# A change to a kernel

A Trainium2 kernel in raw Bass. Each change is traced through the code before it is run; then its result is given, and at the end why.

## The inputs

From the reference program:

~~~python
D_MODEL = 1024
BATCH = 1
SEQ = 256
DEPTH = 2
HEAD_DIM = 64
N_HEADS = D_MODEL // HEAD_DIM
D_MIX = N_HEADS * HEAD_DIM
H_A = N_HEADS // 2
H_B = N_HEADS - H_A
H_C = N_HEADS // 2
H_D = N_HEADS - H_C
D_FF = 256 * ((8 * D_MODEL + 3 * 256 - 1) // (3 * 256))
FFN_RES_WEIGHT = 0.5
Q_BLOCK = 128
MOBA_BLOCK = 256
MOBA_TOPK = 3
MOBA_Q_BLOCK = 64
DILATED_BRANCHES = ((128, 1), (512, 4), (2048, 16))
ROPE_THETA = 10000.0
RMS_EPS = 1e-6
N_EVEN = (DEPTH + 1) // 2
N_ODD = DEPTH // 2
DEPTH_2 = 1
NORM_EPS = 1e-6
PLE_DIM = 256
RW_HEADS = 8
RW_HEAD_DIM = 64
RW_WIDTH = RW_HEADS * RW_HEAD_DIM
RW_DECAY_LORA = 64
RW_ICLR_LORA = 64
RW_GATE_LORA = 128
RW_GN_EPS = 64e-5
RW_COLS = 3 * RW_WIDTH + 2 * RW_DECAY_LORA + 2 * RW_ICLR_LORA + RW_GATE_LORA
MLA_HEADS = 8
MLA_NOPE_DIM = 64
MLA_ROPE_DIM = 32
MLA_V_DIM = 64
MLA_QK_DIM = MLA_NOPE_DIM + MLA_ROPE_DIM
MLA_Q_RANK = 256
MLA_KV_RANK = 128
MLA_COLS = MLA_Q_RANK + MLA_KV_RANK + MLA_ROPE_DIM
N_BRANCHES = 2
def setup_inputs(seed=0):
    out = dict(first_inputs(seed))
    for name, value in second_inputs(seed + 1).items():
        if name != "x":
            out[name + "_2"] = value
    return out
def setup_inputs(seed=0):
    import zlib
    import numpy as np
    out = dict(_drawn_inputs(seed))
    spreads = {}
    factors = {'norm_ffn1': 2.891,
     'g_q_b': 7.936,
     'g_k_b': 8.0,
     'b_f': 3.716,
     'g_q_c': 6.557,
     'g_k_c': 6.888,
     'g_q_d': 8.0,
     'g_k_d': 8.0,
     'norm_ffn2': 3.442,
     'rw_w2_2': 64.0,
     'rw_a0_2': 3.967,
     'rw_k_k_2': 28.072,
     'rw_k_a_2': 8.646,
     'rw_gn_w_2': 26.584,
     'rw_gn_b_2': 64.0,
     'mla_g_qa_2': 8.0,
     'mla_g_kva_2': 5.497,
     'g_ple_2': 63.96,
     'rw_r_k_2': 5.367,
     'g_ffn_2': 8.0,
     'peer_u_2': 2.873}
    for name, (base, spread) in spreads.items():
        noise = np.random.default_rng([zlib.crc32(name.encode()), seed]).standard_normal(out[name].shape)
        drawn = base * np.exp(spread * noise) if base else spread * noise
        out[name] = __import__('jax').numpy.asarray(drawn.astype(out[name].dtype))
    for name, factor in factors.items():
        out[name] = (out[name] * factor).astype(out[name].dtype)
    return out
~~~

## The kernel

This version passes the check below. Parts that the changes do not touch are left out, as marked.

~~~python
from contextlib import ExitStack
import concourse.bass as bass
import numpy as np
from concourse import mybir
F32 = mybir.dt.float32
U32 = mybir.dt.uint32
F32R = mybir.dt.float32r
I32 = mybir.dt.int32
ACT = mybir.ActivationFunctionType
ALU = mybir.AluOpType
AX = mybir.AxisListType
P = 128
T = 256
D = 1024
KC = D // P
HD = 64
# ... lines 17 to 20 left out
N_KEYS = 128
# ... lines 22 to 35 left out
CON = {}
# ... lines 37 to 42 left out
    CON[_name] = _n
    _n += _w
NCON = _n
NFIRST = CON["ident"]
def constants():
# ... lines 48 to 52 left out
    row, col = i[:, None], i[None, :]
# ... lines 54 to 92 left out
    put("count", np.tile(np.arange(16)[None, :], (P, 1)))
# ... lines 94 to 97 left out
    for name, at in VEC.items():
# ... lines 99 to 106 left out
def build(nc, A, out):
    ctx = ExitStack()
    with ctx:
        sb = lambda name, shape, dt=F32: ctx.enter_context(nc.sbuf_tensor(name + "_sb", shape, dt))
# ... lines 111 to 113 left out
        xn = sb("xn", [P, KC, T])
        sq_at = nc.sbuf_base
        sq = sb("sq", [P, KC, T])
        RING = 6
        ring = sb("ring", [P, RING, 2048])
        con = sb("con", [P, NCON])
# ... lines 120 to 124 left out
        small = sb("small", [P, 256])
# ... lines 126 to 128 left out
        bank = [ctx.enter_context(nc.psum_tensor(f"bank{b}", [P, 512], F32)) for b in range(8)]
        def view(at, *shape, dt=None):
            n = int(np.prod(shape))
            assert at + n <= ARENA
            v = arena[:, at : at + n]
            if dt is not None:
                v = v.bitcast(dt)
            names = "abcde"[: len(shape)]
            if len(shape) == 1:
                return v
            return v.rearrange(f"p ({' '.join(names)}) -> p {' '.join(names)}", **{n_: s for n_, s in zip(names[1:], shape[1:])})
        C = lambda name, w, off=0: con[:, CON[name] + off : CON[name] + off + w]
        V = lambda name, c=0: vec[:, VEC[name] + c : VEC[name] + c + 1]
        ident = C("ident", P)
# ... lines 143 to 153 left out
        def S(name):
            if name not in named:
                named[name] = sem(name)
            return named[name]
        SCALE = {0: 0.125, 1: 0.125, 2: 96.0 ** -0.5}
# ... lines 159 to 185 left out
        fill_of, fills = {}, [0] * 8
        def plan(label, b):
            fills[b] += 1
            assert label not in fill_of, label
            fill_of[label] = (b, fills[b])
        def fill_begin(pe, label):
            b, n = fill_of[label]
            if n > 1:
                pe.wait_ge(free[b], n - 1)
            return bank[b]
        def fill_end(ins, label):
            ins.then_inc(full[fill_of[label][0]], 1)
        def take(eng, label):
            b, n = fill_of[label]
            eng.wait_ge(full[b], n)
            return bank[b]
        def give(ins, label):
            ins.then_inc(free[fill_of[label][0]], 1)
        def emptied(eng, label):
            b, n = fill_of[label]
            eng.wait_ge(free[b], n)
# ... lines 207 to 209 left out
            def link(self, eng, ins):
                ins.then_inc(self.s, 1)
                self.n += 1
                eng.wait_ge(self.s, self.n)
        at = {}
# ... lines 215 to 234 left out
        slot = lambda k, *shape: ring[:, k % RING, 0 : int(np.prod(shape))].rearrange("p (k n) -> p k n", k=shape[0])
# ... lines 236 to 259 left out
        MX, NM, RS, RI = (small[:, 128 + 6 * j : 134 + 6 * j] for j in range(4))
# ... lines 261 to 345 left out
        TNTT = [view(UNIT + 2048 * u + 1536, 2, 2, P) for u in range(4)]
        SSC = small[:, 16:24]
        REF = small[:, 24:40].rearrange("p (a c) -> p a c", c=2)
        XX = [view(26368 + 128 * u, P) for u in range(4)]
        UU = [view(26880 + 128 * u, P) for u in range(4)]
        ST = view(1024, 8, P)
        LORA = [view(8960, 512), view(9472, 512), view(27648, 512)]
        MG = view(9984, 8, T)
# ... lines 354 to 388 stand in the diff
        plan_norm(0)
        plan_norm(1)
        plan_layer(0)
        plan_norm(2)
# ... lines 393 to 455 left out
        for m in range(8):
            plan(("br", 1, m), 4 + m % 4)
        for m in range(8):
            plan(("br", 0, m), m % 4)
# ... lines 460 to 475 stand in the diff
        for m in range(8):
            plan(("pg", m), m % 4)
        plan_norm(9)
        def residual_done(eng, n, pairs=range(4)):
            for m in pairs:
                if n in (1, 3, 4, 6, 9):
                    eng.wait_ge(x_ready, 4 * {1: 0, 3: 1, 4: 2, 6: 3, 9: 4}[n] + m + 1)
                elif n:
                    emptied(eng, {2: ("y", 0, m), 5: ("y", 1, m), 7: ("y", 2, m), 8: ("back", m)}[n])
        block = ctx.enter_context(nc.Block())
        @block.sync
        def _(sp):
# ... lines 488 to 545 left out
            for m in range(4):
                sp.wait_ge(xn_ready, KC * 9 + 2 * m + 2)
                sp.dma_start(rows(out)[:, 2 * m : 2 * m + 2, :], xn[:, 2 * m : 2 * m + 2, :]).then_inc(S("stored"), 16)
            sp.wait_ge(S("stored"), 4 * 16)
        @block.tensor
        def _(pe):
            owed = [0]
            owed_pairs = [0]
            def mm(dst, lhsT, rhs, start, stop_, loose=False):
                return pe.matmul(dst, lhsT, rhs, start=start, stop=stop_, skip_group_check=loose)
            def mm3(dst, w_hi, w_lo, x_hi, x_lo, start, stop_, loose=False):
                first = mm(dst, w_hi, x_hi, start, False, loose)
                mm(dst, w_lo, x_hi, False, False, loose)
                return first, mm(dst, w_hi, x_lo, False, stop_, loose)
            def release(ins):
                assert not (owed[0] and owed_pairs[0])
                for n, who in ((owed, slot_free), (owed_pairs, pair_used)):
                    if n[0]:
                        ins.then_inc(who, n[0])
                        n[0] = 0
            def have(k, i=0):
                pe.wait_ge(slot_loaded[k % RING], 16 * (k // RING + 1) + 16 * i)
# ... lines 568 to 576 left out
            def ffn(f, n):
# ... lines 578 to 598 left out
                def down(c, i):
# ... lines 600 to 605 left out
                    for m in range(KC):
                        cols = slice(m * P, (m + 1) * P)
                        first, ins = mm3(bank[m // 2][:, (m % 2) * T : (m % 2 + 1) * T], hi[:, cols], lo[:, cols],
# ... lines 609 to 710 left out
            def layer(l):
                if l == 0:
                    pe.wait_ge(S("masks_loaded"), 16)
                first = 4 * l
# ... lines 715 to 790 left out
            def gates(first, last):
                for m in range(first, last):
                    k = at["gates"] + m // 2
                    if m % 2 == 0:
                        have(k)
                    b = fill_begin(pe, ("gate", m))
                    for kk in range(KC):
                        ins = mm(b[:, 0:T], slot(k, KC, 256)[:, kk, (m % 2) * P : (m % 2 + 1) * P], xn[:, kk, :], kk == 0, kk == KC - 1)
                        if kk == 0:
                            release(ins)
                    fill_end(ins, ("gate", m))
                    owed[0] += m % 2
# ... lines 803 to 848 left out
            def recurrence():
# ... lines 850 to 868 left out
                for j in range(4):
                    c, half = j // 2, j % 2
# ... lines 871 to 970 left out
            def branches_out():
                for pair in range(4):
                    emptied(pe, ("o", 2, pair))
                for branch, src in ((1, YM), (0, YR)):
                    if branch == 0:
                        pe.wait_ge(S("y_rw_ready"), 2)
                    for m in range(8):
# ... lines 978 to 981 left out
                        for kk in range(4):
                            ins = mm(b[:, 0:T], slot(k, 4, 512)[:, kk, (m % 4) * P : (m % 4 + 1) * P], src[:, kk, :], kk == 0, kk == 3)
                            if kk == 0:
                                release(ins)
                        fill_end(ins, ("br", branch, m))
                        if m % 4 == 3:
                            owed[0] += 1
                out_product(2, lambda kk: pe.wait_ge(S("merged"), kk + 1), MG)
            def experts():
                def scores(h):
                    b = fill_begin(pe, ("sc", h))
                    emptied(pe, ("pq", 2 * h))
                    emptied(pe, ("pq", 2 * h + 1))
# ... lines 995 to 1004 stand in the diff
                        b = fill_begin(pe, ("pq", 2 * h + c))
                        for kk in range(KC):
                            if h + c == 0:
                                pe.wait_ge(xn_ready, KC * 7 + kk + 1)
                            ins = mm(b[:, 0:T], slot(k, KC, 256)[:, kk, c * P : (c + 1) * P], xn[:, kk, :], kk == 0, kk == KC - 1)
                            if kk == 0:
# ... lines 1011 to 1046 stand in the diff
                    if m % 2 == 0:
                        have(k)
                    b = fill_begin(pe, ("pg", m))
                    for kk in range(KC):
                        if m == 0:
                            pe.wait_ge(xn_ready, KC * 8 + kk + 1)
                        ins = mm(b[:, 0:T], slot(k, KC, 256)[:, kk, (m % 2) * P : (m % 2 + 1) * P], xn[:, kk, :], kk == 0, kk == KC - 1)
# ... lines 1054 to 1073 left out
        def _(act):
            chain = Chain(act_done)
            act.dma_start(xT[:, :, :], rows(A["xT"])).then_inc(loaded_x, 16)
            act.dma_start(con[:, 0:NFIRST], A["con"][:, 0:NFIRST]).then_inc(loaded_c, 16)
            act.dma_start(vec[:, :], A["vec"]).then_inc(loaded_v, 16)
# ... lines 1079 to 1081 left out
            def high(f, kind, g, i=0):
# ... lines 1083 to 1087 left out
                act.activation(whi(kind, g), ring[:, k % RING, :], ACT.Copy).then_inc(hi_ready, 1)
            def high_qkv(l, s):
# ... lines 1090 to 1093 left out
                act.activation(qhi(s), ring[:, k % RING, :], ACT.Copy).then_inc(hi_ready, 1)
            def norm(n):
# ... lines 1096 to 1104 left out
                for m in range(4):
                    residual_done(act, n, [m])
                    act.activation(sq[:, 2 * m : 2 * m + 2, :], xT[:, 2 * m : 2 * m + 2, :], ACT.Square).then_inc(sq_ready, 1)
# ... lines 1108 to 1111 left out
                if n <= 5:
                    for k in range(KC):
                        act.wait_ge(S("xraw_ready"), KC * n + k + 1)
                        act.activation(xh[:, k, :], sq[:, k, :], ACT.Copy).then_inc(xh_ready, 1)
            def ffn(f):
# ... lines 1117 to 1121 left out
                if f == 0:
                    act.dma_start(con[:, NFIRST:NCON], A["con"][:, NFIRST:NCON]).then_inc(S("masks_loaded"), 16)
                    act.dma_start(WF, rows(A["w_in_cd"][0])[:, :, 3 * D : 3 * D + 8]).then_inc(S("wf_loaded"), 16)
                    act.dma_start(small[0:8, 40:41], A["b_f"].rearrange("a n -> n a")).then_inc(S("bf_loaded"), 16)
                act.preload_act_table(ACT.Silu)
                def chunk(c, i=0):
                    act.wait_ge(gu_ready, base + c + 1 + 4 * i)
                    act.activation(sgate[:, c % 2, :], bank[4 + c % 2][:, 0:T], ACT.Silu).then_inc(silu_ready, 1)
                    act.wait_ge(hraw_ready, base + c + 1 + 4 * i)
                    act.activation(HH[:, c % 2, :], hT[:, c % 2, :], ACT.Copy).then_inc(hh_ready, 1)
# ... lines 1132 to 1140 left out
            def soft(l, n, both):
                base = unit_base[l]
                sm, pr, ptb = (None, PR2, PT2) if both else (SM, PR, PT)
                for t in range(n + 2):
                    if t < n:
                        act.wait_ge(S("max_ready"), base + t + 1)
                        src = take(act, ("s", l, t)) if both else sm[t % 2]
                        for qb, (a, w) in enumerate(((0, T), (T, T)) if both else ((0, P), (P, T))):
                            c = 2 * (t % 3) + qb
                            ins = act.activation(pr[t % 3][:, a : a + w], src[:, a : a + w], ACT.Exp,
                                                 bias=NM[:, c : c + 1], scale=SCALE[l], accum_out=RS[:, c : c + 1])
# ... lines 1152 to 1160 left out
            def layer(l):
# ... lines 1162 to 1166 left out
                first, n = 4 * l, len(qk_pairs[l])
                def roots(i):
                    b = take(act, ("hssq", l, i))
                    if i >= 2:
                        act.wait_ge(S("hn_ready"), first + i - 1)
# ... lines 1172 to 1191 left out
                if l == 1:
# ... lines 1193 to 1196 left out
                    act.activation(FG[0:8, 0, :], FG[0:8, 0, :], ACT.Ln, bias=C("one", 1)[0:8, :]).then_inc(S("fln_ready"), 1)
                else:
                    for t in range(8 + 1):
                        if t < 8:
# ... lines 1201 to 1205 left out
                            act.activation(zl, zl, ACT.Ln, bias=C("one", 1)).then_inc(S("ln_ready"), 1)
# ... lines 1207 to 1211 left out
            def second_in():
                act.preload_act_table(ACT.Sigmoid)
                residual_done(act, 6)
                act.dma_start(LORA[0], A["rw_w2_2"][0].rearrange("d l n -> (d l) n")).then_inc(S("lora_loaded"), 16)
                act.dma_start(LORA[1], A["rw_a2_2"][0].rearrange("d l n -> (d l) n")).then_inc(S("lora_loaded"), 16)
                act.dma_start(LORA[2], A["rw_g2_2"][0]).then_inc(S("lora_loaded"), 16)
# ... lines 1218 to 1228 left out
            def gates(first, last):
                for m in range(first, last):
                    b = take(act, ("gate", m))
                    give(act.activation(GATES[:, m, :], b[:, 0:T], ACT.Copy), ("gate", m))
# ... lines 1233 to 1252 left out
            def recurrence():
# ... lines 1254 to 1257 left out
                for d in range(2):
                    for hp in range(4):
                        j = 4 * d + hp
                        b = take(act, ("lw", d, hp))
                        give(act.activation(CF[:, j, :, :].rearrange("p a b -> p (a b)"), b[:, 0:T], ACT.Sigmoid,
                                            bias=V("rw_w0_2", j)), ("lw", d, hp))
# ... lines 1264 to 1270 left out
                act.activation(sq[:, 0:4, :], KK, ACT.Square).then_inc(S("kksq_ready"), 1)
                for j in range(2):
                    emptied(act, ("kkss", j))
                act.activation(sq[:, 4:8, :], sq[:, 4:8, :], ACT.Sqrt).then_inc(S("kkstd_ready"), 1)
                act.preload_act_table(ACT.Exp)
                act.wait_ge(S("decay_ready"), 1)
                for d, (q, q_in, s) in enumerate(((CF, CE, 1.0), (CE, CF, -1.0))):
                    js = slice(4 * d, 4 * d + 4)
                    act.activation(BT[:, js, :, :], q[:, js, :, :], ACT.Exp, scale=-s).then_inc(S("expd_ready"), 1)
                    act.activation(AR[:, js, :, 0, :], q_in[:, js, :, :], ACT.Exp, scale=s).then_inc(S("expd_ready"), 1)
                    act.activation(AR[:, js, :, 1, :], q[:, js, :, :], ACT.Exp, scale=s).then_inc(S("expd_ready"), 1)
                act.activation(SSC, SSC, ACT.Exp).then_inc(S("carry_ready"), 1)
# ... lines 1283 to 1286 left out
                for w in range(4):
# ... lines 1288 to 1294 left out
                    for u in range(4):
                        b = take(act, ("U", w, u))
                        give(act.activation(UU[u], b[:, 0:P], ACT.Copy), ("U", w, u))
                for j in range(2):
                    emptied(act, ("gmean", j))
                act.activation(sq[:, 0:4, :], YR, ACT.Square).then_inc(S("ysq_ready"), 1)
                for j in range(2):
                    b = take(act, ("gvar", j))
                    give(act.activation(sq[:, 4 + 2 * j : 6 + 2 * j, :].rearrange("p a b -> p (a b)"), b[:, 0:512], ACT.Sqrt,
                                        bias=eps(1), scale=1.0 / HD), ("gvar", j))
                for m in range(8):
                    b = take(act, ("br", 1, m))
                    give(act.activation(MT[:, m, :], b[:, 0:T], ACT.Copy), ("br", 1, m))
# ... lines 1308 to 1336 stand in the diff
                    b = take(act, ("pg", m))
                    give(act.activation(view(4096 + T * m, T), b[:, 0:T], ACT.Sigmoid), ("pg", m))
            for l in range(2):
                norm(3 * l)
                ffn(2 * l)
# ... lines 1342 to 1355 left out
        def _(dve):
# ... lines 1357 to 1361 left out
            def low(f, kind, g, i=0):
                k = at["ffn", f] + place(kind, g)
                dve.wait_ge(hi_ready, SPLIT0["ffn", f] + place(kind, g) + 1 + 6 * i)
                dve.tensor_tensor(wlo(kind, g), ring[:, k % RING, :], whi(kind, g), ALU.subtract).then_inc(split_ready, 1)
            def low_qkv(l, s):
                k = at["qkv", l] + s
                dve.wait_ge(hi_ready, SPLIT0["qkv", l] + s + 1)
                dve.tensor_tensor(qlo(s), ring[:, k % RING, :], qhi(s), ALU.subtract).then_inc(split_ready, 1)
            def norm(n):
# ... lines 1371 to 1380 left out
                for k in range(KC + (2 if split else 0)):
# ... lines 1382 to 1384 left out
                    if split and k >= 2:
                        dve.wait_ge(xh_ready, KC * n + k - 1)
                        dve.tensor_tensor(xl[:, k - 2, :], sq[:, k - 2, :], xh[:, k - 2, :], ALU.subtract).then_inc(xn_ready, 1)
                if f is not None:
                    low(f, "up", 0)
            def ffn(f):
# ... lines 1391 to 1393 left out
                def chunk(c, i=0):
# ... lines 1395 to 1400 left out
                    dve.tensor_tensor(HL[:, c % 2, :], hT[:, c % 2, :], HH[:, c % 2, :], ALU.subtract).then_inc(h_ready, 1)
# ... lines 1402 to 1410 left out
                for m in range(4):
                    dve.wait_ge(y_ready, 4 * f + m + 1)
                    xs = xT[:, 2 * m : 2 * m + 2, :].rearrange("p a b -> p (a b)")
                    dve.scalar_tensor_tensor(out=xs, in0=bank[m][:, :], scalar=0.5, in1=xs, op0=ALU.mult,
                                             op1=ALU.add).then_inc(x_ready, 1)
# ... lines 1416 to 1455 left out
            def layer(l):
# ... lines 1457 to 1467 left out
                def turn(i):
# ... lines 1469 to 1471 left out
                    table = lambda name: C(name, T).unsqueeze(1).broadcast_to([P, 2, T])
# ... lines 1473 to 1512 left out
                causal = lambda t: C("causal", 384)
# ... lines 1514 to 1575 left out
            def recurrence():
# ... lines 1577 to 1591 left out
                dve.tensor_tensor(SSC, CF[:, :, 0, P - 1], REF[:, :, 1], ALU.add).then_inc(S("decay_ready"), 1)
# ... lines 1593 to 1634 left out
                for w, (d, c) in enumerate(WAVES):
# ... lines 1636 to 1642 left out
                    for l in range(7):
                        for u in range(4):
# ... lines 1645 to 1650 left out
                            else:
                                b = take(dve, ("TT", w, l, u))
                                half = TNTT[u].rearrange("p a e t -> p (a e t)")
# ... lines 1654 to 1691 left out
            def branches_out():
# ... lines 1693 to 1696 left out
                for m in range(8):
# ... lines 1698 to 1700 left out
                    dve.tensor_tensor(MG[:, m, :], MG[:, m, :], MT[:, m, :], ALU.add).then_inc(S("merged"), 1)
# ... lines 1702 to 1715 left out
            def best_keys(tb, heads):
                lists = [2 * h + c for h in heads for c in range(2)]
                top16([SC[tb][:, m, :] for m in lists], [SCR[:, j, :] for j in range(len(lists))],
                      [TV[:, tb, m, :] for m in lists], [TI[:, tb, m, :] for m in lists])
            def best_sums(tb, heads):
                n, hs = len(heads), slice(heads[0], heads[-1] + 1)
                tv = TV[:, tb, :, :].rearrange("p (h c) k -> p h c k", c=2)
                link(dve.tensor_tensor(CAND[:, 0:n, :].rearrange("p h (a b) -> p h a b", a=16),
# ... lines 1724 to 1823 stand in the diff
                    emptied(dve, ("pg", m))
                    emptied(dve, ("pp", 4 + m % 4))
                    s = view(4096 + T * m, T)
                    link(dve.tensor_tensor(s, s, PLE[:, m, :], ALU.mult))
                    ins = dve.tensor_tensor(xT[:, m, :], xT[:, m, :], s, ALU.add)
# ... lines 1829 to 1848 left out
        def _(pool):
# ... lines 1850 to 1871 left out
            pool.dma_start(POS[64:96, :], A["positions"].partition_broadcast(32)).then_inc(S("pos_loaded"), 16)
# ... lines 1873 to 1884 left out
            for w, (d, c) in enumerate(WAVES):
                for l in range(7):
                    for u in range(4):
# ... lines 1888 to 1890 left out
                        else:
                            b, n = fill_of["W", w, l - 1, u]
                            pool.wait_ge(full[b], n)
                            if l == 1:
# ... lines 1895 to 1933 stand in the diff
    arrays = {}
    take = lambda name: np.ascontiguousarray(np.asarray(inputs[name]))
    arrays["xT"] = np.ascontiguousarray(take("x")[0].T)
    arrays["pT"] = np.ascontiguousarray(take("p_2")[0, 0].T)
    arrays["positions"] = take("positions_2")[0]
    keys = take("peer_sub_keys_2")[0].reshape(16, N_KEYS, P)
    arrays["sub_keys_t"] = np.ascontiguousarray(keys.transpose(0, 2, 1))
    arrays["con"] = constants()
# ... lines 1942 to 1956 left out
~~~

## The check

Each version is built for the chip and then run in the instruction-level simulator with its race detector on. The run must end, and the outputs must be finite and agree with the reference within bounds. A version can fail by a data race, a semaphore race, a deadlock, NaN or inf, wrong values, a read of memory that it has not written, or a refusal by the build. The simulator fills memory that was never written with NaN and refuses most reads of bytes that still belong to an earlier tile.

## Change 1, to the kernel above

~~~diff
--- before.py
+++ after.py
@@ -354,35 +354,38 @@
         MT = view(12032, 8, T)
         WAVES = [(0, 0), (1, 1), (0, 1), (1, 0)]
         HTOK = view(0, 2, D)
-        ACC = view(2048, 2, D)
-        QP = view(4096, 16, T)
-        SC = [view(8192, 16, P), view(16384, 16, P)]
-        GB = 8
-        GR = view(4096, GB, D)
-        SCR = view(12288, 4, P)
-        TV = view(12800, 2, 16, 16)
-        TI = view(13312, 2, 16, 16, dt=U32)
-        TIF = view(13824, 2, 16, 16)
-        CAND = view(15104, 2, 256)
-        CSCR = view(15616, 2, 256)
-        BV = view(19200, 8, 16)
-        BP = view(19328, 8, 16, dt=U32)
-        BI = view(18432, 2, P, dt=U32)
-        BF = view(18688, 2, P)
-        EQ = view(19712, 2, 32, 16)
-        ACC2 = view(20736, D)
-        E0 = view(21760, P)
-        E1 = view(21888, P)
-        EIDX = view(22016, 2, P, dt=U32)
-        GATE = view(22272, 2, P)
-        DOTS = view(22528, 2, P)
-        WT = view(22784, 2, P)
-        PEX = view(23040, 8, 16)
-        STAGE = sb("stage", [P, 16], U32)
-        DSTAGE = small[:, 80:88]
-        WSTAGE = small[:, 96:104]
-        SUM8 = small[:, 112:128]
-        JUNK = [view(23168 + D * j, D) for j in range(2)]
+        SC = [view(2048, 16, P), view(4096, 16, P)]
+        QP = view(6144, 4, T)
+        ACC = [view(6144, D), view(2048, D)]
+        SCR = view(7168, 2, P)
+        TV = view(7424, 2, 16, 16)
+        TI = view(7936, 2, 16, 16, dt=U32)
+        TIF = view(8448, 2, 16, 16)
+        CAND = view(8960, 1, 256)
+        CSCR = view(9216, 1, 256)
+        BV = view(9472, 2, 8, 16)
+        BP = view(9728, 2, 8, 16, dt=U32)
+        BI = view(9984, 2, 16, dt=U32)
+        BF = view(10016, 2, 16)
+        EQ = view(10048, 2, 16, 16)
+        E0 = view(10560, 16)
+        E1 = view(10576, 16)
+        NEGM = view(10592, 16)
+        SUMX = view(10608, 16)
+        RINV = view(10624, 16)
+        EIDX = view(10640, 2, P, dt=U32)
+        DOTS = view(10896, 2, P)
+        WT = view(11152, 2, P)
+        PEX = view(11408, 2, P)
+        ND = 8
+        DG = [view(11664 + P * j, P) for j in range(ND)]
+        JUNK = [sq[:, 4 * j : 4 * j + 4, :].rearrange("p a b -> p (a b)") for j in range(2)]
+        spare = con[:, CON["causal"] : CON["causal"] + 3 * D]
+        UROW = [view(12688 + D * j, D) for j in range(7)]
+        VROW = [view(12688 + D * j, D) for j in range(7, 12)] + [spare[:, D * j : D * (j + 1)] for j in range(3)]
+        NU, NV = len(UROW), len(VROW)
+        UNITS = [(tb, h) for tb in range(2) for h in range(8)]
+        FIRST_HEADS = 6
         PIN = view(25216, 2, T)
         KEYS = view(25728, 16, P)
         PLE = view(25728, 8, T)
@@ -460,16 +463,15 @@
         for m in range(4):
             plan(("y", 2, m), m)
         plan_norm(7)
-        for h in range(8 + 1):
-            if h < 8:
-                plan(("pq", 2 * h), 2 * h % 4)
-                plan(("pq", 2 * h + 1), (2 * h + 1) % 4)
-            if h:
-                plan(("sc", h - 1), 4 + (h - 1) % 2)
-        for j in range(4):
-            plan(("htok", j), 6 + j % 2)
+        for h in range(8):
+            for c in range(2):
+                plan(("pq", 2 * h + c), 4 + c)
+            plan(("sc", h), 6)
+            if h == 0:
+                for j in range(4):
+                    plan(("htok", j), 7 - j % 2)
         for m in range(8):
-            plan(("pp", m), m % 4)
+            plan(("pp", m), 4 + m % 4)
         for j in range(4):
             plan(("back", j), 4 + j)
         plan_norm(8)
@@ -995,10 +997,9 @@
                     for tb in range(2):
                         for c in range(2):
                             at_ = (2 * tb + c) * P
-                            ins = mm(b[:, at_ : at_ + P], QP[:, 2 * h + c, tb * P : (tb + 1) * P], KEYS[:, 2 * h + c, :], True, True)
+                            ins = mm(b[:, at_ : at_ + P], QP[:, (2 * h + c) % 4, tb * P : (tb + 1) * P], KEYS[:, 2 * h + c, :], True, True)
                     fill_end(ins, ("sc", h))
-                pe.wait_ge(S("keys_loaded"), 16)
-                for h in range(8):
+                def queries(h):
                     k = at["wq"] + h
                     have(k)
                     for c in range(2):
@@ -1011,36 +1012,63 @@
                                 release(ins)
                         fill_end(ins, ("pq", 2 * h + c))
                     owed[0] += 1
-                    if h:
-                        scores(h - 1)
-                scores(7)
-                for j in range(4):
-                    b = fill_begin(pe, ("htok", j))
-                    for i in range(4):
-                        ins = pe.transpose(b[:, i * P : (i + 1) * P], xn[:, 4 * (j % 2) + i, (j // 2) * P : (j // 2 + 1) * P], ident)
-                        if j + i == 0:
-                            release(ins)
-                    fill_end(ins, ("htok", j))
-                k = at["pp"]
-                have(k)
-                pe.wait_ge(S("p_loaded"), 16)
-                for m in range(8):
-                    b = fill_begin(pe, ("pp", m))
-                    for kk in range(2):
-                        ins = mm(b[:, 0:T], slot(k, 2, 1024)[:, kk, m * P : (m + 1) * P], PIN[:, kk, :], kk == 0, kk == 1)
-                    fill_end(ins, ("pp", m))
-                owed[0] += 1
-                for j in range(4):
-                    b = fill_begin(pe, ("back", j))
-                    for i in range(4):
-                        tb = i % 2
-                        if j == 0:
-                            pe.wait_ge(S("summed"), tb + 1)
-                        m = 2 * j + i // 2
-                        ins = pe.transpose(b[:, i * P : (i + 1) * P], ACC[:, tb, m * P : (m + 1) * P], ident)
-                        if i == 0:
-                            release(ins)
-                    fill_end(ins, ("back", j))
+                    scores(h)
+                def tokens():
+                    for j in range(4):
+                        b = fill_begin(pe, ("htok", j))
+                        for i in range(4):
+                            ins = pe.transpose(b[:, i * P : (i + 1) * P], xn[:, 4 * (j % 2) + i, (j // 2) * P : (j // 2 + 1) * P], ident)
+                            if j + i == 0:
+                                release(ins)
+                        fill_end(ins, ("htok", j))
+                def projection():
+                    k = at["pp"]
+                    have(k)
+                    pe.wait_ge(S("p_loaded"), 16)
+                    for m in range(8):
+                        b = fill_begin(pe, ("pp", m))
+                        for kk in range(2):
+                            ins = mm(b[:, 0:T], slot(k, 2, 1024)[:, kk, m * P : (m + 1) * P], PIN[:, kk, :], kk == 0, kk == 1)
+                            if m + kk == 0:
+                                release(ins)
+                        fill_end(ins, ("pp", m))
+                    owed[0] += 1
+                def weighted_rows(u):
+                    tb, h = UNITS[u]
+                    for e in range(16):
+                        n = 16 * u + e
+                        pe.wait_ge(S("diag_ready"), n + 1)
+                        pe.wait_ge(S(f"v{n % NV}_loaded"), 16 * (n // NV + 1))
+                        for half in range(2):
+                            b = bank[2 * tb + half]
+                            ins = mm(b[:, :], DG[n % ND], VROW[n % NV][:, 512 * half : 512 * half + 512],
+                                     h + e == 0, h + e == 22)
+                            if half == 0:
+                                release(ins)
+                        ins.then_inc(S("v_used"), 1)
+                def back(tb):
+                    for j in range(4):
+                        b = fill_begin(pe, ("back", j)) if tb == 0 else bank[fill_of["back", j][0]]
+                        for i in range(2):
+                            m = 2 * j + i
+                            pe.wait_ge(S("sums_out"), 2 * tb + m // 4 + 1)
+                            ins = pe.transpose(b[:, (2 * i + tb) * P : (2 * i + tb + 1) * P], ACC[tb][:, m * P : (m + 1) * P], ident)
+                        if tb == 1:
+                            fill_end(ins, ("back", j))
+                pe.wait_ge(S("keys_loaded"), 16)
+                for h in range(FIRST_HEADS):
+                    queries(h)
+                    if h == 0:
+                        tokens()
+                for u in range(16):
+                    weighted_rows(u)
+                    if u == 0:
+                        for h in range(FIRST_HEADS, 8):
+                            queries(h)
+                        projection()
+                    if u == 9:
+                        back(0)
+                back(1)
             def ple():
                 for m in range(8):
                     k = at["pg"] + m // 2
@@ -1308,29 +1336,46 @@
                 act.dma_start(PIN, rows(A["pT"])).then_inc(S("p_loaded"), 16)
                 act.dma_start(KEYS, A["sub_keys_t"].rearrange("h d k -> d h k")).then_inc(S("keys_loaded"), 16)
             def experts():
-                for h in range(8 + 1):
-                    if h < 8:
-                        for m in (2 * h, 2 * h + 1):
-                            b = take(act, ("pq", m))
-                            give(act.activation(QP[:, m, :], b[:, 0:T], ACT.Copy), ("pq", m))
-                    if h:
-                        b = take(act, ("sc", h - 1))
-                        sc = b[:, 0:512].rearrange("p (t c k) -> p t c k", t=2, c=2)
-                        act.activation(SC[0][:, 2 * h - 2 : 2 * h, :], sc[:, 0, :, :], ACT.Copy)
-                        give(act.activation(SC[1][:, 2 * h - 2 : 2 * h, :], sc[:, 1, :, :], ACT.Copy), ("sc", h - 1))
-                for j in range(4):
-                    b = take(act, ("htok", j))
-                    give(act.activation(HTOK[:, j // 2, (j % 2) * 512 : (j % 2 + 1) * 512], b[:, 0:512], ACT.Copy), ("htok", j))
-                for m in range(8):
-                    b = take(act, ("pp", m))
-                    give(act.activation(PLE[:, m, :], b[:, 0:T], ACT.Copy), ("pp", m))
-                for tb in range(2):
+                def head_out(h):
+                    for m in (2 * h, 2 * h + 1):
+                        b = take(act, ("pq", m))
+                        give(act.activation(QP[:, m % 4, :], b[:, 0:T], ACT.Copy), ("pq", m))
+                    b = take(act, ("sc", h))
+                    sc = b[:, 0:512].rearrange("p (t c k) -> p t c k", t=2, c=2)
+                    act.activation(SC[0][:, 2 * h : 2 * h + 2, :], sc[:, 0, :, :], ACT.Copy)
+                    give(act.activation(SC[1][:, 2 * h : 2 * h + 2, :], sc[:, 1, :, :], ACT.Copy), ("sc", h))
+                for h in range(FIRST_HEADS):
+                    head_out(h)
+                    if h == 0:
+                        for j in range(4):
+                            b = take(act, ("htok", j))
+                            give(act.activation(HTOK[:, j // 2, (j % 2) * 512 : (j % 2 + 1) * 512], b[:, 0:512], ACT.Copy), ("htok", j))
+                for u, (tb, h) in enumerate(UNITS):
+                    es = slice(16 * h, 16 * h + 16)
                     act.preload_act_table(ACT.Exp)
-                    act.wait_ge(S("gate_in_ready"), tb + 1)
-                    act.activation(PEX, PEX, ACT.Exp).then_inc(S("gate_exp_ready"), 1)
+                    act.wait_ge(S("best_known"), u + 1)
+                    act.activation(PEX[:, tb, es], BV[:, tb, h, :], ACT.Exp, bias=NEGM[:, u : u + 1],
+                                   accum_out=SUMX[:, u : u + 1]).then_inc(S("gate_exp_ready"), 1)
                     act.preload_act_table(ACT.Gelu)
-                    act.wait_ge(S("dots_ready"), 16 * (tb + 1))
-                    act.activation(WT[:, tb, :], DOTS[:, tb, :], ACT.Gelu).then_inc(S("gelu_ready"), 1)
+                    act.wait_ge(S("u_used"), 16 * (u + 1))
+                    act.activation(WT[:, tb, es], DOTS[:, tb, es], ACT.Gelu).then_inc(S("gelu_ready"), 1)
+                    act.wait_ge(S("weights_known"), u + 1)
+                    for e in range(16):
+                        n = 16 * u + e
+                        if n >= ND:
+                            act.wait_ge(S("v_used"), n - ND + 1)
+                        act.activation(DG[n % ND], ident, ACT.Copy, scale=WT[:, tb, 16 * h + e : 16 * h + e + 1]).then_inc(S("diag_ready"), 1)
+                    if u == 0:
+                        for m in range(FIRST_HEADS, 8):
+                            head_out(m)
+                        for m in range(8):
+                            b = take(act, ("pp", m))
+                            give(act.activation(PLE[:, m, :], b[:, 0:T], ACT.Copy), ("pp", m))
+                    if h == 7:
+                        act.wait_ge(S("v_used"), 128 * (tb + 1))
+                        for half in range(2):
+                            act.activation(ACC[tb][:, 512 * half : 512 * half + 512], bank[2 * tb + half][:, :],
+                                           ACT.Copy).then_inc(S("sums_out"), 1)
             def ple():
                 act.preload_act_table(ACT.Sigmoid)
                 for m in range(8):
@@ -1724,100 +1769,66 @@
                                        tv[:, hs, 0, :].unsqueeze(3).broadcast_to([P, n, 16, 16]),
                                        tv[:, hs, 1, :].unsqueeze(2).broadcast_to([P, n, 16, 16]), ALU.add))
                 top16([CAND[:, j, :] for j in range(n)], [CSCR[:, j, :] for j in range(n)],
-                      [BV[:, h, :] for h in heads], [BP[:, h, :] for h in heads])
+                      [BV[:, tb, h, :] for h in heads], [BP[:, tb, h, :] for h in heads])
                 dve.tensor_copy(TIF[:, tb, 2 * heads[0] : 2 * heads[-1] + 2, :], TI[:, tb, 2 * heads[0] : 2 * heads[-1] + 2, :])
-                es = slice(16 * heads[0], 16 * heads[-1] + 16)
-                bp = BP[:, hs, :].rearrange("p h e -> p (h e)")
+                bp = BP[:, tb, hs, :].rearrange("p h e -> p (h e)")
                 for half, (op, m) in enumerate(((ALU.logical_shift_right, 4), (ALU.bitwise_and, 15))):
-                    ins = dve.tensor_scalar(BI[:, half, es], bp, m, None, op)
+                    ins = dve.tensor_scalar(BI[:, half, :], bp, m, None, op)
                 link(ins)
-                link(dve.tensor_copy(BF[:, :, es], BI[:, :, es]))
+                link(dve.tensor_copy(BF, BI))
                 ti = TIF[:, tb, :, :].rearrange("p (h c) k -> p h c k", c=2)
-                count = C("count", 16).unsqueeze(1).broadcast_to([P, 16 * n, 16])
+                count = C("count", 16).unsqueeze(1).broadcast_to([P, 16, 16])
                 for half in range(2):
-                    eq = EQ[:, half, 0 : 16 * n, :]
-                    ins = dve.tensor_tensor(eq, BF[:, half, es].unsqueeze(2).broadcast_to([P, 16 * n, 16]), count, ALU.is_equal)
+                    ins = dve.tensor_tensor(EQ[:, half, :, :], BF[:, half, :].unsqueeze(2).broadcast_to([P, 16, 16]), count, ALU.is_equal)
                 link(ins)
                 for half in range(2):
-                    eq4 = EQ[:, half, 0 : 16 * n, :].rearrange("p (h e) i -> p h e i", h=n)
-                    ins = dve.tensor_tensor(eq4, eq4, ti[:, hs, half, :].unsqueeze(2).broadcast_to([P, n, 16, 16]), ALU.mult)
+                    ins = dve.tensor_tensor(EQ[:, half, :, :], EQ[:, half, :, :], ti[:, heads[0], half, :].unsqueeze(1).broadcast_to([P, 16, 16]), ALU.mult)
                 link(ins)
                 for half in range(2):
-                    ins = dve.tensor_reduce((E0, E1)[half][:, es], EQ[:, half, 0 : 16 * n, :], AX.X, ALU.add)
+                    ins = dve.tensor_reduce((E0, E1)[half], EQ[:, half, :, :], AX.X, ALU.add)
                 link(ins)
-            def rows_of(tb):
+            def rows_of(u):
+                tb, h = UNITS[u]
                 link(dve.scalar_tensor_tensor(out=E0, in0=E0, scalar=float(N_KEYS), in1=E1, op0=ALU.mult, op1=ALU.add))
-                dve.tensor_scalar(EIDX[:, tb, :], E0, float(N_KEYS * N_KEYS - 1), None, ALU.min).then_inc(S("rows_known"), 1)
-                dve.tensor_tensor(PEX, BV, BV[:, :, 0:1].broadcast_to([P, 8, 16]), ALU.subtract).then_inc(S("gate_in_ready"), 1)
-            def gates(tb):
-                dve.wait_ge(S("gate_exp_ready"), tb + 1)
-                link(dve.tensor_reduce(SUM8[:, 0:8], PEX, AX.X, ALU.add))
-                link(dve.reciprocal(SUM8[:, 8:16], SUM8[:, 0:8]))
-                link(dve.tensor_tensor(GATE[:, tb, :].rearrange("p (h e) -> p h e", h=8), PEX,
-                                       SUM8[:, 8:16].unsqueeze(2).broadcast_to([P, 8, 16]), ALU.mult))
+                dve.tensor_scalar(EIDX[:, tb, 16 * h : 16 * h + 16], E0, float(N_KEYS * N_KEYS - 1), None, ALU.min).then_inc(S("rows_known"), 1)
+                dve.tensor_scalar(NEGM[:, u : u + 1], BV[:, tb, h, 0:1], -1.0, None, ALU.mult).then_inc(S("best_known"), 1)
             def experts():
-                for h in range(8):
+                def best(u):
+                    tb, h = UNITS[u]
                     emptied(dve, ("sc", h))
-                    best_keys(0, [h])
-                    best_sums(0, [h])
-                rows_of(0)
-                gates(0)
+                    best_keys(tb, [h])
+                    best_sums(tb, [h])
+                    rows_of(u)
+                def weights(u):
+                    tb, h = UNITS[u]
+                    es = slice(16 * h, 16 * h + 16)
+                    dve.wait_ge(S("gate_exp_ready"), u + 1)
+                    link(dve.reciprocal(RINV[:, u : u + 1], SUMX[:, u : u + 1]))
+                    dve.wait_ge(S("gelu_ready"), u + 1)
+                    dve.scalar_tensor_tensor(out=WT[:, tb, es], in0=WT[:, tb, es], scalar=RINV[:, u : u + 1], in1=PEX[:, tb, es],
+                                             op0=ALU.mult, op1=ALU.mult).then_inc(S("weights_known"), 1)
+                best(0)
+                best(1)
                 for j in range(4):
                     emptied(dve, ("htok", j))
-                used = S("rows_used")
-                def dots(tb, first, n):
-                    q = 2 * tb
-                    with dve.Fori(0, n) as i:
-                        for j in range(8):
-                            dve.wait_ge(S(f"row{j}_loaded"), 16 * (16 * q + first + 1) + 16 * i)
-                            if j >= 2:
-                                dve.wait_ge(used, 8 * (16 * q + first) + j - 1 + 8 * i)
-                            dve.tensor_tensor_reduce(JUNK[j % 2], GR[:, j, :], HTOK[:, tb, :], 1.0, 0.0, ALU.mult, ALU.add,
-                                                     DSTAGE[:, j : j + 1]).then_inc(used, 1)
-                        dve.wait_ge(used, 8 * (16 * q + first + 1) + 8 * i)
-                        dve.tensor_copy(DOTS[:, tb, bass.ds(i * 8 + 8 * first, 8)], DSTAGE).then_inc(S("dots_ready"), 1)
-                        dve.wait_ge(S("dots_ready"), 16 * tb + first + 1 + i)
-                def weights(tb):
-                    dve.wait_ge(S("gelu_ready"), tb + 1)
-                    link(dve.tensor_tensor(WT[:, tb, :], WT[:, tb, :], GATE[:, tb, :], ALU.mult))
-                def sums(tb, first, n):
-                    q = 2 * tb + 1
-                    with dve.Fori(0, n) as i:
-                        dve.wait_ge(used, 8 * (16 * q + first) + 8 * i)
-                        dve.tensor_copy(WSTAGE, WT[:, tb, bass.ds(i * 8 + 8 * first, 8)]).then_inc(S("wstage"), 1)
-                        dve.wait_ge(S("wstage"), 16 * tb + first + 1 + i)
-                        for j in range(8):
-                            dve.wait_ge(S(f"row{j}_loaded"), 16 * (16 * q + first + 1) + 16 * i)
-                            if j >= 2:
-                                dve.wait_ge(used, 8 * (16 * q + first) + j - 1 + 8 * i)
-                            acc = ACC2 if j % 2 else ACC[:, tb, :]
-                            dve.scalar_tensor_tensor(out=acc, in0=GR[:, j, :], scalar=WSTAGE[:, j : j + 1],
-                                                     in1=acc, op0=ALU.mult, op1=ALU.add).then_inc(used, 1)
-                def join(tb):
-                    dve.wait_ge(used, 8 * 16 * (2 * tb + 2))
-                    dve.tensor_tensor(ACC[:, tb, :], ACC[:, tb, :], ACC2, ALU.add).then_inc(S("summed"), 1)
-                link(dve.memset(ACC, 0.0))
-                link(dve.memset(ACC2, 0.0))
-                for step, block_rows in ((0, dots), (1, sums)):
-                    if step:
-                        weights(0)
-                    done = 0
-                    for h in range(4 * step, 4 * step + 4):
-                        for find, n in ((best_keys, 2 if done == 0 else 1), (best_sums, 2)):
-                            block_rows(0, done, n)
-                            find(1, [h])
-                            done += n
-                    if step:
-                        rows_of(1)
-                    block_rows(0, done, 16 - done)
-                join(0)
-                dve.wait_ge(S("summed"), 1)
-                link(dve.memset(ACC2, 0.0))
-                gates(1)
-                dots(1, 0, 16)
-                weights(1)
-                sums(1, 0, 16)
-                join(1)
+                for u, (tb, h) in enumerate(UNITS):
+                    for e in range(16):
+                        n = 16 * u + e
+                        dve.wait_ge(S(f"u{n % NU}_loaded"), 16 * (n // NU + 1))
+                        if n >= 2:
+                            dve.wait_ge(S("u_used"), n - 1)
+                        dve.tensor_tensor_reduce(JUNK[n % 2], UROW[n % NU], HTOK[:, tb, :], 1.0, 0.0, ALU.mult, ALU.add,
+                                                 DOTS[:, tb, 16 * h + e : 16 * h + e + 1]).then_inc(S("u_used"), 1)
+                        if e == 3 and u:
+                            weights(u - 1)
+                        if u + 2 < 16:
+                            if e == 5:
+                                emptied(dve, ("sc", UNITS[u + 2][1]))
+                                best_keys(UNITS[u + 2][0], [UNITS[u + 2][1]])
+                            if e == 9:
+                                best_sums(UNITS[u + 2][0], [UNITS[u + 2][1]])
+                                rows_of(u + 2)
+                weights(15)
                 residual(("back",))
             def ple():
                 for m in range(8):
@@ -1895,39 +1906,22 @@
                                 emptied(pool, ("W", w, 0, u))
                         mask = C("level", P, (7 * d + l) * P).unsqueeze(1).broadcast_to([P, 2, P])
                         pool.tensor_tensor(LV[u], M4[u][:, :, 0, :], mask, ALU.mult).then_inc(S("level_ready"), 1)
-            used = S("rows_used")
-            for h in range(8):
-                emptied(pool, ("sc", h))
-            def gather(q, table, i, half, fresh):
-                tb = q // 2
-                stage = STAGE[:, 8 * half : 8 * half + 8]
-                if not fresh:
-                    row_free = pool.snap(free_rows)
-                pool.tensor_copy(stage, EIDX[:, tb, bass.ds(i * 16 + 8 * half, 8)]).then_inc(S("staged"), 1)
-                pool.wait_ge(S("staged"), 16 * q + half + 1 + 2 * i)
-                for j in range(8):
-                    if not fresh:
-                        if j:
-                            row_free = pool.snap(free_rows)
-                        pool.wait_ge(used, row_free)
-                        pool.reg_add(free_rows, free_rows, 1)
-                    pool.indirect_dma_start(out=GR[:, j, :], out_offset=None, in_=A[table][0],
-                                            in_offset=bass.IndirectOffsetOnAxis(ap=stage[:, j : j + 1], axis=0))\
-                        .then_inc(S(f"row{j}_loaded"), 16)
-            pool.wait_ge(S("rows_known"), 1)
-            free_rows = pool.alloc_register("free_rows")
-            pool.reg_mov(free_rows, 1)
-            gather(0, "peer_u_2", 0, 0, True)
-            gather(0, "peer_u_2", 0, 1, False)
-            with pool.Fori(1, 8) as i:
-                for half in range(2):
-                    gather(0, "peer_u_2", i, half, False)
-            for q, table in ((1, "peer_v_2"), (2, "peer_u_2"), (3, "peer_v_2")):
-                if q == 2:
-                    pool.wait_ge(S("rows_known"), 2)
-                with pool.Fori(0, 8) as i:
-                    for half in range(2):
-                        gather(q, table, i, half, False)
+            def rows_in(u, e, table, row, used, loaded):
+                tb, h = UNITS[u]
+                n = 16 * u + e
+                if n >= len(row):
+                    pool.wait_ge(S(used), n - len(row) + 1)
+                pool.indirect_dma_start(out=row[n % len(row)], out_offset=None, in_=A[table][0],
+                                        in_offset=bass.IndirectOffsetOnAxis(ap=EIDX[:, tb, 16 * h + e : 16 * h + e + 1], axis=0))\
+                    .then_inc(S(f"{loaded}{n % len(row)}_loaded"), 16)
+            for u in range(17):
+                if u < 16:
+                    pool.wait_ge(S("rows_known"), u + 1)
+                for e in range(16):
+                    if u < 16:
+                        rows_in(u, e, "peer_u_2", UROW, "u_used", "u")
+                    if u:
+                        rows_in(u - 1, e, "peer_v_2", VROW, "v_used", "v")
 def kernel(**inputs):
     import concourse.bacc as bacc
     from concourse.bass_utils import run_bass_kernel_spmd
~~~

### Trace

1. Hunks in order.
 - Views: SC, QP (4 slots), ACC, SCR and the top-16 buffers are repacked into 2048..11664. DG is 8 slots, JUNK moves onto `sq`, UROW has 7 slots, VROW has 8 (three inside `con`), and STAGE is dropped.
 - Plans: pq goes to banks 4/5, sc to 6, htok to 7/6, pp to 4..7 and back to 4..7. Banks 0..3 are left unplanned.
 - PE: `queries`, `tokens`, `projection`, `weighted_rows`, `back`.
 - ACT: `head_out`, per-unit Exp and Gelu, diagonals, sums copied out.
 - DVE: one head per unit, `rows_of(u)`, new dots and weights.
 - Pool: static interleaved gathers of u and v rows.

2. Do the views overlap while live? QP is 6144..7168, SCR ..7424, TV ..7936, TI ..8448, TIF ..8960, CAND ..9216, CSCR ..9472, BV ..9728, BP ..9984, BI ..10016, BF ..10048, EQ ..10560. E0, E1, NEGM, SUMX and RINV run to 10640. EIDX ends at 10896, DOTS 11152, WT 11408, PEX 11664, and DG 11664+1024 = 12688. UROW runs to 19856 and VROW 7..11 to 24976, below PIN at 25216. Among the repacked views two aliases remain, both through ACC.

3. `ACC[0]` = 6144..7168 is QP. ACT writes it at u=7, after `v_used` 128; the last QP reader, `scores(7)`, was already taken by ACT through `("sc", 7)` in the u==0 block. `ACC[1]` = 2048..3072 is half of SC[0]. Only tb=0 keys read it, the last for unit 7, and ACT writes at u=15 after waiting `best_known` 16. Both are ordered.

4. Do the new views land on live older data? MG is 9984..12032 and MT 12032..14080. PE waits `xn_ready` for norm 7 before the first query, which follows the residual of `("y",2,m)`, hence PE's MG reads and DVE's MT reads. Pool starts only after `rows_known` 1. Many of the remaining arena owners are left out.

5. `spare` covers 3072 columns from "causal". `ident`, `count` and the norms' constants must lie outside it. The CON table is left out, so this cannot be closed; the known residents, causal (384) and level, are dead by then. Pool's own level reads precede the outputs consumed long before the gathers.

6. JUNK on `sq`: norm 7 squares are consumed before `xn_ready`. Row n waits `u_used >= n-1`, meaning row n-2, the same JUNK slot, is complete. Norm 8's Square on ACT comes after ACT's own `u_used` 256 wait. No write is left in flight.

7. PSUM fills. Bank 6 in plan order: sc0, htok1, htok3, sc1, and so on. PE runs `queries(0)`, `scores(0)`, `tokens()`, then `queries(1)`, the same order. Heads 6 and 7 then pp then back also match. Banks 0..3 hold long groups: start at `h + e == 0`, stop at 22, reached only by 7+15. tb=0 uses banks 0 and 1, tb=1 uses 2 and 3, so the matmuls of tb=1 do not write the banks that ACT copies out at u=7. The transposes interposed are in banks 4..7, so they clear no bits in open groups.

8. `back`: column `(2 * i + tb) * P` with m = 2j+i reproduces the old layout. tb=0 waits sums_out 1 or 2, tb=1 waits 3 or 4, with m//4 picking the 512-column half. tb=1 skips `fill_begin`, but nothing else fills those banks between, and only its last transpose increments full. DVE cannot read early.

9. Row rings. u row n waits `u_used >= n-6`, so row n-7, its slot's last, has been used. v row n waits `v_used >= n-7`, row n-8. The `v_used` increment sits on the second half's matmul, and matmuls complete in order, so both reads are done. Each slot has its own loaded semaphore with one DMA in flight; for n=7, slot 0 expects 32. For n=255, UROW slot 3 expects 16*37 = 592 against 37 loads (3, 10, ..., 255). VROW slot 7 expects 512. DG n waits `v_used >= n-7`, likewise correct.

10. Is there a circular wait? At u=0 ACT needs `weights_known` 1, given by DVE at u=1, e=3, row 19. Pool has issued u rows 16..19 and v rows 0..3 by then; v row 8 is the first to wait for `v_used`. ACT has already issued Gelu for unit 0 after `u_used` 16. Diagonal 15 needs `v_used` 8, from v rows 0..7. Those need u rows up to 23, whose wait of 17 is met. PE then finishes unit 0 and runs heads 6 and 7 and pp, while ACT serves them after its diagonals. DVE wants head 6 only at u=4.

11. Middle trip, u=4. To issue u row 67 Pool must first pass v row 50, needing `v_used` 43. That is a row of unit 2, whose weights DVE produced at u=3, e=3, and ACT makes unit 2's diagonals before unit 3's Exp. DVE's `weights(3)` then needs Gelu of unit 3: `u_used` 64, reached. Last trip: `weights(15)` follows the loop and Pool's u=16 supplies the v rows. PE's `back(0)` after u=9 waits for copies ACT makes at u=7. No cycle.

12. Ring release. `queries(5)` owes one, released by the first matmul of `weighted_rows(0)`. The debt of `queries(7)` falls on projection's m+kk==0 and projection's on unit 1. A half-0 matmul carries only slot_free, half 1 only v_used. Every debt is paid.

13. QP slots: head h+2 reuses h's. ACT has taken `("sc", h)` before writing them. PLE overwrites KEYS only after pp is full, and ACT took sc 7 first.

14. DVE operands. With n=1, bp is [P,16] and BI[:,half,:] is [P,16]; `ti[:, heads[0], half, :]` unsqueezes to [P,16,16] over the key list, matching EQ. E0 is [P,16]. `rows_of` links E0 before EIDX. NEGM reads BV behind links. DOTS columns reach Gelu after `u_used`; WT is scaled after gelu_ready, RINV through a link, and PEX after gate_exp_ready. The maths is exp(v-max)/sum times gelu(dot), as before.

15. DG is `ident` copied with a per-partition `scale`, giving diag(w); the product diag(w).T @ VROW sums w_e * row_e per token. Operands are fp32 SBUF into one 512-column bank. The Trainium skill's page on ScalarE allows scale as a [128,1] pointer; Copy is among every table set's filler functions. Whether the builder objects to Copy with a pointer scale is not printed.

16. Weighing: no fault follows from the printed lines. The riskiest new access is the gather into `spare`, whose end rests on the unseen CON order; Copy with a pointer scale comes next. Among the visible ones the riskiest is reuse of VROW, closed by `pool.wait_ge(S(used), n - len(row) + 1)`. The forecast is that the version passes.

Verdict before the run: it passes the check (chance of passing: 77 in 100).

### Result

The version passed the check. It also gave the right result on a Trainium2 chip.

## Why change 1 passed

A near version deadlocked:

~~~text
DeadlockException: Deadlock detected!
simulate(): machine quiescent with 13 timeline(s) still parked — deadlock:
  Core 0: ACT waits for PE, PE waits for ACT.
  The program has branches, so an instruction said to be still to come may never run.
  Core 0: ACT is stuck at I-11328 (Activation, kernel.py:1382): bank0_full (Sem117) is 72 and must be >= 73. PE I-9284 (Matmult, kernel.py:560) would add 1, but comes 421 instructions after I-8706, where PE is stuck; 1 more instruction would add to it.
[cut]
~~~

From that version to this one:

~~~diff
--- before.py
+++ after.py
@@ -473,7 +473,4 @@
         for m in range(8):
             plan(("pp", m), 4 + m % 4)
-        for tb in range(2):
-            for half in range(2):
-                plan(("acc", tb, half), 2 * tb + half)
         for j in range(4):
             plan(("back", j), 4 + j)
@@ -1045,6 +1042,4 @@
                         for half in range(2):
                             b = bank[2 * tb + half]
-                            if h + e == 0:
-                                fill_begin(pe, ("acc", tb, half))
                             ins = mm(b[:, :], DG[n % ND], VROW[n % NV][:, 512 * half : 512 * half + 512],
                                      h + e == 0, h + e == 22)
@@ -1057,5 +1052,5 @@
                         for i in range(2):
                             m = 2 * j + i
-                            emptied(pe, ("acc", tb, m // 4))
+                            pe.wait_ge(S("sums_out"), 2 * tb + m // 4 + 1)
                             ins = pe.transpose(b[:, (2 * i + tb) * P : (2 * i + tb + 1) * P], ACC[tb][:, m * P : (m + 1) * P], ident)
                         if tb == 1:
@@ -1378,7 +1373,8 @@
                             give(act.activation(PLE[:, m, :], b[:, 0:T], ACT.Copy), ("pp", m))
                     if h == 7:
+                        act.wait_ge(S("v_used"), 128 * (tb + 1))
                         for half in range(2):
-                            b = take(act, ("acc", tb, half))
-                            give(act.activation(ACC[tb][:, 512 * half : 512 * half + 512], b[:, :], ACT.Copy), ("acc", tb, half))
+                            act.activation(ACC[tb][:, 512 * half : 512 * half + 512], bank[2 * tb + half][:, :],
+                                           ACT.Copy).then_inc(S("sums_out"), 1)
             def ple():
                 act.preload_act_table(ACT.Sigmoid)
~~~

The fragile place is the hand-over of the finished sums from PE to ACT. Banks 0 to 3 carry open groups of 128 rows per `tb`, and ACT may copy them only once the last matmul is done. The line that keeps this right is `act.wait_ge(S("v_used"), 128 * (tb + 1))`. `v_used` rises once per row, on the half-1 matmul; 8 units of 16 rows give 128, then 256. The Trainium skill's TensorE page has matmuls complete in order, so half 0 is complete too.

The near version planned `("acc", tb, half)` and called `fill_begin` and `take`, but no differing or unchanged line calls `fill_end` for that label. `take` therefore waited for a fill number that nothing signalled: `bank0_full (Sem117) is 72 and must be >= 73`. The next increment on that semaphore lay 421 instructions beyond the place where PE was stuck. PE was waiting for ACT, likely for `diag_ready` of unit 8, since ACT had stopped after unit 7.

The rule comes from the code: every planned label needs a signal that its consumer can receive. The new wait closes no cycle: `weighted_rows(7)` needs only diagonals that ACT issued earlier, and Pool's v row 127 follows u row 143, whose wait is `u_used` 137, reachable because `weights(7)` needs nothing later from ACT. `back` now waits on `sums_out`, 2 per `tb`.

The trace in hindsight. The forecast was right. Steps 3 and 9 decided it: `v_used` 128 before the copy, and its increment on the second half's matmul. Step 11 ended at "No cycle" without following ACT's wait for `v_used` 128 back through PE and Pool, the very hand-over that the near version broke, so the main risk was only partly closed. Step 4 left other arena owners to left-out lines. Step 5 rested on the unseen CON order, and step 15 left open Copy with a pointer scale; the pass in the simulator, and the right result on the chip, settle both for this version.

To carry over. When a long PSUM accumulation is handed over through counted bank fills or through a per-row counter, find the instruction that raises the count the consumer waits for, and check that the producer can reach it without anything the consumer does later.
